# A change to a kernel

A Trainium2 kernel in raw Bass. Each change is traced through the code before it is run; then its result is given, and at the end why.

## The inputs

From the reference program:

~~~python
D_MODEL = 1024
BATCH = 1
SEQ = 1024
DEPTH = 1
RET_HEADS = 4
RET_HEAD_DIM = 128
RET_WIDTH = RET_HEADS * RET_HEAD_DIM
RET_CHUNK = 128
SWA_Q_HEADS = 8
SWA_KV_HEADS = 2
SWA_HEAD_DIM = 64
SWA_WIDTH = SWA_Q_HEADS * SWA_HEAD_DIM
SWA_KV_WIDTH = SWA_KV_HEADS * SWA_HEAD_DIM
WINDOW = 128
MIX_WIDTH = RET_WIDTH + SWA_WIDTH
IN_COLS = 4 * RET_WIDTH + SWA_WIDTH + 2 * SWA_KV_WIDTH
ROPE_THETA = 10000.0
PEER_HEADS = 8
PEER_N_KEYS = 128
PEER_N_EXPERTS = PEER_N_KEYS * PEER_N_KEYS
PEER_QUERY_DIM = 256
PEER_HALF = PEER_QUERY_DIM // 2
PEER_TOPK = 16
PEER_TOKEN_BLOCK = 128
LN_EPS = 1e-5
GN_EPS = 1e-6
ALPHA = (2.0 * DEPTH) ** 0.25
BETA = (8.0 * DEPTH) ** -0.25
NEG_INF = -1e30
kernel_name = "hymba_retnet_swa_peer_deepnorm"
_drawn_inputs = setup_inputs
def setup_inputs(seed: int = 0) -> dict:
    key = jax.random.key(seed)
    ks = jax.random.split(key, 13)
    f32 = jnp.float32
    col_scale = jnp.concatenate([
        jnp.ones((2 * RET_WIDTH,), f32),
        jnp.full((RET_WIDTH,), BETA, f32),
        jnp.ones((RET_WIDTH,), f32),
        jnp.ones((SWA_WIDTH + SWA_KV_WIDTH,), f32),
        jnp.full((SWA_KV_WIDTH,), BETA, f32),
    ])
    x = jax.random.normal(ks[0], (BATCH, SEQ, D_MODEL), f32)
    w_in = jax.random.normal(ks[1], (DEPTH, D_MODEL, IN_COLS), f32) * (D_MODEL ** -0.5) * col_scale
    ret_gn_w = 1.0 + 0.02 * jax.random.normal(ks[2], (DEPTH, RET_WIDTH), f32)
    swa_sinks = 0.5 * jax.random.normal(ks[3], (DEPTH, SWA_Q_HEADS), f32)
    w_out = jax.random.normal(ks[4], (DEPTH, MIX_WIDTH, D_MODEL), f32) * (MIX_WIDTH ** -0.5) * BETA
    ln1_w = 1.0 + 0.02 * jax.random.normal(ks[5], (DEPTH, D_MODEL), f32)
    ln1_b = 0.02 * jax.random.normal(ks[6], (DEPTH, D_MODEL), f32)
    w_pq = jax.random.normal(ks[7], (DEPTH, D_MODEL, PEER_HEADS * PEER_QUERY_DIM), f32) * (D_MODEL ** -0.5)
    peer_sub_keys = jax.random.normal(ks[8], (DEPTH, PEER_HEADS, 2, PEER_N_KEYS, PEER_HALF), f32) * (PEER_HALF ** -0.5)
    peer_u = jax.random.normal(ks[9], (DEPTH, PEER_N_EXPERTS, D_MODEL), f32) * (D_MODEL ** -0.5) * BETA
    peer_v = jax.random.normal(ks[10], (DEPTH, PEER_N_EXPERTS, D_MODEL), f32) * BETA
    ln2_w = 1.0 + 0.02 * jax.random.normal(ks[11], (DEPTH, D_MODEL), f32)
    ln2_b = 0.02 * jax.random.normal(ks[12], (DEPTH, D_MODEL), f32)
    return {"x": x, "w_in": w_in, "ret_gn_w": ret_gn_w, "swa_sinks": swa_sinks, "w_out": w_out,
            "ln1_w": ln1_w, "ln1_b": ln1_b, "w_pq": w_pq, "peer_sub_keys": peer_sub_keys,
            "peer_u": peer_u, "peer_v": peer_v, "ln2_w": ln2_w, "ln2_b": ln2_b}
def setup_inputs(seed=0):
    import zlib
    import numpy as np
    out = dict(_drawn_inputs(seed))
    spreads = {}
    factors = {'ret_gn_w': 5.7, 'swa_sinks': 8.0, 'ln2_w': 2.829, 'ln2_b': 2.887}
    for name, (base, spread) in spreads.items():
        noise = np.random.default_rng([zlib.crc32(name.encode()), seed]).standard_normal(out[name].shape)
        drawn = base * np.exp(spread * noise) if base else spread * noise
        out[name] = __import__('jax').numpy.asarray(drawn.astype(out[name].dtype))
    for name, factor in factors.items():
        out[name] = (out[name] * factor).astype(out[name].dtype)
    return out
~~~

## The kernel

This version passes the check below. Parts that the changes do not touch are left out, as marked.

~~~python
from contextlib import ExitStack
import itertools
import numpy as np
import concourse.bass as bass
from concourse import mybir
F32 = mybir.dt.float32
F32R = mybir.dt.float32r
U32 = mybir.dt.uint32
ACT = mybir.ActivationFunctionType
ALU = mybir.AluOpType
AX = mybir.AxisListType
P = 128
D = 1024
T = 1024
KT = D // P
TB = T // P
RH, RD = 4, 128
RW = RH * RD
QH, KVH, SD = 8, 2, 64
G = QH // KVH
SW, SKV = QH * SD, KVH * SD
COLS = 4 * RW + SW + 2 * SKV
ALPHA = 2.0 ** 0.25
LN_EPS, GN_EPS = 1e-5, 1e-6
PH, NK, TOPK = 8, 128, 16
PAIRS = 2 * PH
NEG = -1e30
LOWEST = -3.0e38
GROUP = 4
GT = 32
NG = NK // GROUP
GB = 2
XU = 64
DB = TB - GB
DT = DB * P
UB = 3
ZB = TB - UB
ZT = ZB * P
def bc(ap, axis, n):
    v = ap.unsqueeze(axis)
    shape = list(v.shape)
    shape[axis] = n
    return v.to_broadcast(shape)
def wait(eng, sem, value):
    if not isinstance(value, int) or value > 0:
        eng.wait_ge(sem, value)
def turns(eng, n, turn, last=1):
    turn(0)
    with eng.Fori(1, n - last) as i:
        turn(i)
    for i in range(n - last, n):
        turn(i)
class Chain:
    def __init__(self, eng, sem):
        self.eng, self.sem, self.n = eng, sem, 0
    def link(self, ins):
        self.n += 1
        ins.then_inc(self.sem, 1)
        self.eng.wait_ge(self.sem, self.n)
    def restart(self):
        self.eng.wait_ge(self.sem, self.n)
        self.eng.sem_clear(self.sem)
        self.n = 0
def memory(nc, ctx):
    def sb(name, shape, dt=F32):
        return ctx.enter_context(nc.sbuf_tensor(name, shape, dt))
    def bank(name):
        return ctx.enter_context(nc.psum_tensor(name, [P, 512], F32))
    def sem(name):
        return ctx.enter_context(nc.semaphore(name))
    return sb, bank, sem
def carve_late(room, *shapes):
    ends = list(itertools.accumulate([int(np.prod(shape)) for shape in shapes], initial=0))
    return [part(room.late[:, a:b], shape) for a, b, shape in zip(ends, ends[1:], shapes)]
def part(piece, shape):
    names = "abc"[:len(shape)]
    return piece.rearrange(f"p ({' '.join(names)}) -> p {' '.join(names)}", **dict(zip(names, shape)))
def project(nc, d, room):
    chunks = [("rot", 0, 512), ("rot", 512, 512), ("copy", 1024, 512), ("silu", 1536, 512),
              ("rot64", 2048, 512), ("kv", 2560, 256)]
    NB = 4
    OUT = 3
    WAVE = 3
    HALF = T // 2
    with ExitStack() as ctx:
        sb, bank, sem = memory(nc, ctx)
# ... lines 87 to 107 left out
        def finished(n):
            return (res_act, sum(by_act[:n + 1])) if by_act[n] else (res_dve, n + 1 - sum(by_act[:n + 1]))
# ... lines 110 to 171 left out
                def split_w(c, k):
                    w = chunks[c][2]
                    act.wait_ge(w_here[k], 16 * (c + 1))
                    if c >= 2:
                        act.wait_ge(tile_done, TB * (c - 1))
                    nc.scalar.activation(w_hi[:, c % 2, k, 0:w], w_raw[:, k, 0:w], ACT.Copy).then_inc(w_his, 1)
# ... lines 178 to 194 left out
            def _(pool):
                for c, (_, _, w) in enumerate(chunks):
                    for k in range(KT):
                        pool.wait_ge(w_his, c * KT + k + 1)
                        nc.gpsimd.tensor_tensor(w_lo[:, c % 2, k, 0:w], w_raw[:, k, 0:w],
                                                w_hi[:, c % 2, k, 0:w].bitcast(F32), ALU.subtract).then_inc(w_los, 1)
# ... lines 201 to 203 left out
                def rotate(src, out, cos, sin, heads, half):
                    n = heads * 2 * half
                    s4 = src.rearrange("p (h a f) -> p h a f", h=heads, a=2)
                    c4 = t_cos[:, 0:n].rearrange("p (h a f) -> p h a f", h=heads, a=2)
                    n4 = t_sin[:, 0:n].rearrange("p (h a f) -> p h a f", h=heads, a=2)
                    o4 = out.rearrange("p (h a f) -> p h a f", h=heads, a=2)
                    cosb = bc(bc(cos, 1, 2), 1, heads)
                    sinb = bc(bc(sin, 1, 2), 1, heads)
                    nc.vector.tensor_tensor(c4, s4, cosb, ALU.mult)
                    chain.link(nc.vector.tensor_tensor(n4, s4, sinb, ALU.mult))
                    chain.link(nc.vector.tensor_tensor(o4[:, :, 0], c4[:, :, 0], n4[:, :, 1], ALU.subtract))
                    return nc.vector.tensor_tensor(o4[:, :, 1], c4[:, :, 1], n4[:, :, 0], ALU.add)
# ... lines 216 to 244 left out
        sb, _, sem = memory(nc, ctx)
# ... lines 246 to 258 left out
        self.picked_g, self.z_rows = self.carve(UB, PH * TOPK), self.carve(UB, PH * TOPK)
# ... lines 260 to 278 left out
    def carve(self, *shape):
        n = int(np.prod(shape))
        piece = self.room[:, self.taken:self.taken + n]
        self.taken += n
        return part(piece, shape)
def attend(nc, d, hT_hi, hT_lo, room, spent):
    with ExitStack() as ctx:
        sb, bank, sem = memory(nc, ctx)
# ... lines 287 to 310 left out
        RQ, RK, SQ, SK = b[3], b[4], b[5], b[0]
        RS, Y, KV = b[4], b[5], b[4]
        PV, YT, MIX, HT = b[0], b[1:3], b[6:8], b[6:8]
# ... lines 314 to 332 left out
        def parts(i):
            return not (isinstance(i, int) and i == TB), not (isinstance(i, int) and i == 0)
        with nc.Block() as block:
# ... lines 336 to 339 left out
                def load_qk(i):
                    for c in (slice(0, 2 * RW), slice(4 * RW, COLS - SKV)):
                        sp.dma_start(pj[:, c], proj[i][:, c]).then_inc(qk_here, 16)
                def load_v(i):
                    for c in (slice(2 * RW, 4 * RW), slice(COLS - SKV, COLS)):
                        sp.dma_start(pj[:, c], proj[i][:, c]).then_inc(v_here, 16)
                def load_wo(k):
                    sp.dma_start(wo_raw[k % 4][:], d["w_out"][:, k]).then_inc(wo_here[k % 4], 16)
# ... lines 348 to 383 left out
                def project_out(i, a):
                    c = slice(a * 512, (a + 1) * 512)
                    for k in range(KT):
                        nc.tensor.matmul(MIX[a][:], yT_hi[:, k], wo_hi[:, k, c], start=(k == 0), stop=False)
                        nc.tensor.matmul(MIX[a][:], yT_hi[:, k], wo_lo[:, k, c], start=False, stop=False)
                        last = nc.tensor.matmul(MIX[a][:], yT_lo[:, k], wo_hi[:, k, c],
                                                start=False, stop=(k == KT - 1))
                    last.then_inc(mixed, 1)
# ... lines 392 to 477 left out
                def split_wo(ks):
                    for k in ks:
                        act.wait_ge(wo_here[k % 4], 16 * (k // 4 + 1))
                        nc.scalar.activation(wo_hi[:, k], wo_raw[k % 4][:], ACT.Copy).then_inc(wo_his, 1)
# ... lines 482 to 513 left out
            def _(pool):
                def split_wo(ks):
                    for k in ks:
                        pool.wait_ge(wo_his, k + 1)
                        nc.gpsimd.tensor_tensor(wo_lo[:, k], wo_raw[k % 4][:], wo_hi[:, k].bitcast(F32),
                                                ALU.subtract).then_inc(wo_los, 1)
                def turn(i):
# ... lines 521 to 537 left out
                    if back:
                        pool.wait_ge(lvar_here, i)
                        nc.gpsimd.tensor_tensor(l_rstd[:], l_var[:], minus_half[:, 0:1], ALU.pow).then_inc(lrstd_here, 1)
                    if front:
                        pool.wait_ge(var_here, i + 1)
                        nc.gpsimd.tensor_tensor(gn_rstd[:], gn_var[:], minus_half[:], ALU.pow).then_inc(rstd_here, 1)
                        if not back:
                            split_wo(range(4, KT))
                            pool.wait_ge(norm_here, 48)
                nc.gpsimd.memset(minus_half[:], -0.5).then_inc(own_pool, 1)
                pool.wait_ge(own_pool, 1)
                for past in spent:
                    pool.sem_clear(past)
                pool.wait_ge(const_here, 16 * 5)
                turns(pool, TB + 1, turn)
            @block.vector
            def _(v):
                chain = Chain(v, own)
                link = chain.link
                def turn(i):
                    front, back = parts(i)
                    if front:
                        wait(v, kept, i)
                        v.wait_ge(qkT, 4 * i + 2)
                        nc.vector.tensor_copy(rkT[:].rearrange("p h t -> p (h t)"), RK[:]).then_inc(q_evac_v, 1)
# ... lines 563 to 648 left out
class TopK:
    KEPT = [(0, 2, 16), (2, 2, 8), (4, 4, 4), (8, 8, 2)]
# ... lines 651 to 668 left out
    def top16(self, link, values, left, out, index):
        nc = self.nc
        link(nc.vector.max(out[:, 0:8], values))
        nc.vector.max_index(index[:, 0:8], out[:, 0:8], values)
        link(nc.vector.match_replace(left, out[:, 0:8], values, LOWEST))
        link(nc.vector.max(out[:, 8:16], left))
        link(nc.vector.max_index(index[:, 8:16], out[:, 8:16], left))
    def side(self, link, p, b, h, scores):
        self.top16(link, scores, self.s_left[:, p], self.top[:, p], self.top_i[:, b % 2, p, h])
# ... lines 678 to 691 left out
    def gaps(self, b):
        best = self.best[:, b % 2]
        return self.nc.vector.tensor_tensor(self.gap[:, b % 2], best, bc(best[:, :, 0], 2, TOPK), ALU.subtract)
# ... lines 695 to 711 left out
    def match(self, link, at):
        nc = self.nc
        rows = self.ab[:, :, at:at + 2].rearrange("p a h k -> p a (h k)")
        link(nc.vector.tensor_tensor(self.pick[:], bc(rows, 3, TOPK),
                                     bc(bc(self.places[:], 1, 2 * TOPK), 1, 2), ALU.is_equal))
# ... lines 717 to 731 left out
    def exp(self, b):
        return self.nc.scalar.activation(self.gap_e[:, b % 2], self.gap[:, b % 2], ACT.Exp)
    def gates(self, link, b):
        nc = self.nc
        link(nc.vector.tensor_reduce(self.gap_sum[:], self.gap_e[:, b % 2], AX.X, ALU.add))
        link(nc.vector.reciprocal(self.gap_r[:], self.gap_sum[:]))
        link(nc.vector.tensor_tensor(self.found[:, b % 2, 2], self.gap_e[:, b % 2], bc(self.gap_r[:], 2, TOPK), ALU.mult))
class ExpertTiles:
    def __init__(self, nc, ctx, room):
        sb, _, sem = memory(nc, ctx)
        self.ident, self.iota = room.ident, room.iota
        self.h_own = room.carve(D)
# ... lines 744 to 752 left out
    def hi(self, e):
        self.nc.scalar.activation(self.u_hi[e][:], self.u_raw[e][:], ACT.Copy).then_inc(self.u_hi_in[e], 1)
    def lo(self, e):
        self.nc.gpsimd.tensor_tensor(self.u_lo[e][:], self.u_raw[e][:], self.u_hi[e][:].bitcast(F32),
                                     ALU.subtract).then_inc(self.u_lo_in[e], 1)
def score(nc, d, hT_hi, hT_lo, tk, tiles, ahead):
    HT = T // 2
    with ExitStack() as ctx:
        sb, bank, sem = memory(nc, ctx)
# ... lines 762 to 776 left out
        with nc.Block() as block:
            @block.sync
            def _(sp):
                def load(h):
                    for p in range(2):
                        wait(sp, w_los, 2 * h - 1 + p)
                        sp.dma_start(w_raw[p], d["w_pq"][2 * h + p]).then_inc(w_here[p], 16)
                sp.dma_start(keysT[:], d["keysT"]).then_inc(keys_here, 16)
# ... lines 785 to 792 left out
            def _(pe):
                def query(h, p, a):
                    if a == 0:
                        pe.wait_ge(w_los, 2 * h + p + 1)
                    c = slice(a * HT, (a + 1) * HT)
                    for k in range(KT):
                        nc.tensor.matmul(q_ps[p][a][:], w_hi[p][:, k], hT_hi[:, k, c], start=(k == 0), stop=False)
                        nc.tensor.matmul(q_ps[p][a][:], w_hi[p][:, k], hT_lo[:, k, c], start=False, stop=False)
                        last = nc.tensor.matmul(q_ps[p][a][:], w_lo[p][:, k], hT_hi[:, k, c],
                                                start=False, stop=(k == KT - 1))
                    last.then_inc(q_done, 1)
                def scores(h, p):
                    for a in range(2):
                        pe.wait_ge(q_act, 4 * h + 2 * p + a + 1)
                        wait(pe, s_act, 4 * h)
                        for n in range(4):
                            tb = 4 * a + n
                            last = nc.tensor.matmul(s_ps[p][a][:, n * P:(n + 1) * P], qT[p][:, tb * P:(tb + 1) * P],
                                                    keysT[:, bass.ds(2 * h + p, 1), :].rearrange("p a k -> p (a k)"),
                                                    start=True, stop=True)
                        last.then_inc(s_done, 1)
                def turn(h):
                    query(h, 0, 0)
                    query(h, 0, 1)
                    query(h, 1, 0)
                    if isinstance(h, int) and h == 0:
                        pe.wait_ge(keys_here, 16)
                    scores(h, 0)
                    query(h, 1, 1)
                    scores(h, 1)
                turns(pe, PH, turn)
            @block.scalar
            def _(act):
                def split_w(h, p):
                    act.wait_ge(w_here[p], 16 * h + 16)
                    wait(act, q_done, 4 * h - 2 + 2 * p)
                    nc.scalar.activation(w_hi[p][:], w_raw[p], ACT.Copy).then_inc(w_his, 1)
                def query(h, p, a):
                    act.wait_ge(q_done, 4 * h + 2 * p + a + 1)
                    nc.scalar.activation(qT[p][:, a * HT:(a + 1) * HT], q_ps[p][a][:], ACT.Copy).then_inc(q_act, 1)
                def scores(h, p, a):
                    act.wait_ge(s_done, 4 * h + 2 * p + a + 1)
                    wait(act, s_stored, 16 * h)
                    wait(act, s_taken, h)
                    nc.scalar.activation(s_out[:, 4 * a:4 * a + 4, p], s_ps[p][a][:].rearrange("p (t k) -> p t k", k=NK),
                                         ACT.Copy).then_inc(s_act, 1)
                def turn(h):
                    last = isinstance(h, int) and h == PH - 1
# ... lines 841 to 861 left out
            @block.gpsimd
            def _(pool):
                pool.wait_ge(tiles.u_hi_in[0], 1)
                tiles.lo(0)
            @block.vector
# ... lines 867 to 869 left out
                def split_w(h, p):
                    v.wait_ge(w_his, 2 * h + p + 1)
                    nc.vector.tensor_tensor(w_lo[p][:], w_raw[p], w_hi[p][:].bitcast(F32),
                                            ALU.subtract).then_inc(w_los, 1)
                def search(h, b):
                    for p in range(2):
                        tk.side(link, p, b, h, tk.s_cp[:, b, p])
                    tk.pairs(link, b, h)
                    if h % 2:
                        tk.decode(link, b, h - 1, 2)
                        tk.match(link, 0)
                        tk.weigh(link, b, h // 2)
# ... lines 882 to 900 left out
def experts_in(nc, d, hT_hi, hT_lo, tk, tiles, ahead):
    CUT = ZT - 2 * P
    Q = PH // 2
    RING, EARLY = 6, 4
    PIECES = [(kind, h) for h in range(PH) for kind in (0, 1, "pairs")]
# ... lines 906 to 908 left out
    TOPK_SLOTS = 28
    DOTS = UB * PH * TOPK - XU
    SLOTS = 32
    PER_TURN = [34, 40, 34, 34, 34, 34, 62, 48]
    GATE_SLOTS = [SLOTS - 2] * (DB - 1) + [21]
    GATE_BLOCKS = list(range(UB, TB)) + list(range(GB, UB))
    DOT_BLOCKS = [0] + list(range(GB, UB)) + list(range(1, GB))
    FIRST = TB - DB
    PRODUCTS_AT = [28, 28, 29, 29, 30, 31][:ZB]
    with ExitStack() as ctx:
        sb, bank, sem = memory(nc, ctx)
# ... lines 920 to 926 left out
        rows_in = ahead.rows + ahead.v_raw
        rows_in = rows_in + [sb(f"u_rows{i}", [P, D]) for i in range(RING - len(rows_in))]
        h_own = tiles.h_own
        z_first, z_rest = [bank(f"z_first{e}") for e in range(2)], bank("z_rest")
        z_ps = [[z_first[e][:, 0:CUT], z_rest[:, e * 2 * P:(e + 1) * 2 * P]] for e in range(2)]
        h_ps = ctx.enter_context(nc.psum_tensor("h_ps", [P, D], F32))
        g_ps = [ctx.enter_context(nc.psum_tensor(f"g_ps{g}", [P, 4, NK], F32)) for g in range(2)]
        near = ctx.enter_context(nc.psum_tensor("near", [P, 512], F32))
# ... lines 935 to 943 left out
        hot_in = [sem(f"hot_in{g}") for g in range(2)]
        hot_g_in = [sem(f"hot_g_in{g}") for g in range(2)]
        g_done = [sem(f"g_done{g}") for g in range(2)]
        g_read = [sem(f"g_read{g}") for g in range(2)]
        g_stored = [sem(f"g_stored{b}") for b in range(2)]
        picked_in, h_here, h_taken = sem("picked_in"), sem("h_own_here"), sem("h_own_taken")
        late_gelu = sem("late_gelu")
        row_here = [sem(f"u_row_here{i}") for i in range(RING)]
        row_used = sem("u_row_used")
        own = sem("own_dve4")
        def own_rows(s, k):
            first, end = 8 if s == 0 else 0, 3 * SLOTS // 4 if s == TB - 1 else SLOTS
            n = end - first
            at = [sum(PER_TURN[:s]) + PER_TURN[s] * min(max(j - first, 0), n) // n for j in (k, k + 1)]
            return range(at[0], at[1])
        def pieces_at(k):
            n = len(PIECES)
            return PIECES[n * k // TOPK_SLOTS:n * (k + 1) // TOPK_SLOTS] if k < TOPK_SLOTS else []
        def steps_at(s, k):
            if s < FIRST or k < 1:
                return range(0)
            n, first = GATE_SLOTS[s - FIRST], SLOTS * (s - FIRST)
            k = min(k - 1, n)
            return range(first + SLOTS * k // n, first + SLOTS * min(k + 1, n) // n)
        def chunk(gm):
            return Q * (GATE_BLOCKS[gm // Q] - GB) + gm % Q
        LAST = GATE_BLOCKS[-1] - GB
        last_chunks = slice(Q * LAST, Q * LAST + Q)
        other_chunks = slice(0, Q * LAST) if LAST else slice(Q, Q * DB)
        with nc.Block() as block:
            @block.sync
            def _(sp):
                scores = d["scores"].rearrange("n h p k -> (n h) p k")
                gates = d["gates"].rearrange("c e i t -> e c (i t)")
                sp.wait_ge(ahead.h_out, 16 * TB)
                sp.dma_start(h_own[:], d["h"][DOT_BLOCKS[0]]).then_inc(h_here, 16)
                sp.wait_ge(ahead.s_stored, 16 * PH)
                moved = 1
                for m in range(Q * TB):
                    for j in range(2):
                        if m < Q * (TB - 2):
                            x = 2 * (m % 2) + j
                            wait(sp, s_taken[x], m // 2)
                            sp.dma_start(s_in[x][:], scores[2 * m + j + 2 * PH].rearrange(
                                "p (a k) -> p a k", a=2)).then_inc(s_here[x], 16)
                        for e in range(2):
                            if 2 * m + j:
                                sp.wait_ge(u_lo_in[e], 2 * m + j)
                                sp.dma_start(u_raw[e][:], d["uT"][4 * m + 2 * j + e]).then_inc(u_here[e], 16)
                    if moved < UB and own_rows(m // Q, m % Q * 8).start > PH * TOPK * (moved - 1):
                        sp.wait_ge(h_taken, moved)
                        sp.dma_start(h_own[:], d["h"][DOT_BLOCKS[moved]]).then_inc(h_here, 16)
                        moved += 1
                    n = m - Q * (TB - 1)
                    if n == 0:
                        sp.wait_ge(found_in, TB - 2)
                        sp.wait_ge(h_taken, UB)
                        for e in range(2):
                            sp.wait_ge(z_stored[e], 16 * 2)
                        sp.dma_start(ahead.z_in[:], d["z"].rearrange("n e t -> e n t")[:, 0:GROUP]).then_inc(ahead.z_here, 16)
                    elif n == 1:
                        for b in range(2):
                            sp.wait_ge(g_stored[b], 16 * Q * (DB - 1) // 2)
                        sp.dma_start(ahead.g_in[:, other_chunks], gates[:, other_chunks, 0:GROUP * GT]
                                     ).then_inc(ahead.g_here, 16)
                    elif n == 3:
                        sp.wait_ge(row_used, DOTS)
                        for e in range(2):
                            sp.dma_start(ahead.v_raw[e][:], d["v"][e]).then_inc(ahead.v_here[e], 16)
                        for b in range(2):
                            sp.wait_ge(g_stored[b], 16 * Q * DB // 2)
                        sp.dma_start(ahead.g_in[:, last_chunks], gates[:, last_chunks, 0:GROUP * GT]
                                     ).then_inc(ahead.g_here, 16)
                        for e in range(2):
                            sp.wait_ge(z_stored[e], 16 * 4)
                        sp.dma_start(ahead.g_in1[:], gates[:, :, GROUP * GT:2 * GROUP * GT]).then_inc(ahead.z1_here, 16)
# ... lines 1020 to 1024 left out
            def _(pe):
                pe.wait_ge(const_here, 16)
                def z_half(tile, a):
                    e, i = tile % 2, tile // 2
                    if a == 0:
                        pe.wait_ge(u_lo_in[e], i + 1)
                        wait(pe, z_read[e], 2 * i)
                    else:
                        wait(pe, z_read[1 - e], 2 * ((tile + 1) // 2))
                    cols = slice(UB * P, UB * P + CUT) if a == 0 else slice(UB * P + CUT, T)
                    o = z_ps[e][a]
# ... lines 1036 to 1040 left out
                def gates(step):
                    g = step % 2
                    pe.wait_ge(hot_g_in[g], step // 2 + 1)
                    wait(pe, g_read[g], step // 2)
                    for t in range(4):
                        last = nc.tensor.matmul(g_ps[g][:, t], hot[g][:, 1, t], hot1_g[g][:, t], start=True, stop=True)
                    last.then_inc(g_done[g], 1)
                for s in range(TB):
                    for k in range(SLOTS):
# ... lines 1050 to 1052 left out
                        if k == 0 and s >= FIRST:
                            b = GATE_BLOCKS[s - FIRST]
                            pe.wait_ge(found_in, b - 1 if b >= UB else TB - 1)
                            wait(pe, g_read[0], SLOTS // 2 * (s - FIRST))
                            for n in range(3):
                                src = tk.found[:, b % 2, n].rearrange("p h k -> p (h k)") if b >= UB else kept[:, n]
# ... lines 1059 to 1061 left out
            def _(act):
                def split_u(tile):
                    e, i = tile % 2, tile // 2
                    act.wait_ge(u_here[e], 16 * (i + 1))
                    wait(act, z_done[e], 2 * i)
                    tiles.hi(e)
                def scale_hot(step):
                    g, t0 = step % 2, 4 * (step % SLOTS)
                    act.wait_ge(hot_in[g], step // 2 + 1)
                    for t in range(4):
                        last = nc.scalar.activation(hot1_g[g][:, t], hot[g][:, 0, t], ACT.Copy,
                                                    scale=gT[:, t0 + t:t0 + t + 1])
                    last.then_inc(hot_g_in[g], 1)
                def take_gates(step):
                    g, gm, n = step % 2, step // 8, step % 8
                    b = gm % 2
                    act.wait_ge(g_done[g], step // 2 + 1)
                    if n == 0:
                        wait(act, g_stored[b], 16 * (gm // 2))
                    nc.scalar.activation(g_sb[b][:, :, 4 * n:4 * n + 4].rearrange("p i t -> p t i"), g_ps[g][:],
                                         ACT.Copy).then_inc(g_read[g], 1)
                    if n == 7:
                        act.wait_ge(g_read[0], 4 * gm + 4)
                        act.wait_ge(g_read[1], 4 * gm + 4)
                        act.dma_start(d["gates"][chunk(gm)], g_sb[b][:]).then_inc(g_stored[b], 16)
                for s in range(TB):
                    for k in range(SLOTS):
                        tile, a = s * SLOTS // 2 + k // 2, k % 2
                        e, i = tile % 2, tile // 2
                        if a == 0 and tile < NK - 1:
                            split_u(tile + 1)
                        act.wait_ge(z_done[e], 2 * i + a + 1)
                        if a == 0:
                            wait(act, z_stored[e], 16 * i)
                        c = slice(0, CUT) if a == 0 else slice(CUT, ZT)
                        nc.scalar.activation(z_sb[e][:, c], z_ps[e][a], ACT.Gelu).then_inc(z_read[e], 1)
# ... lines 1098 to 1101 left out
                            act.wait_ge(gaps, 1)
                            tk.exp(0).then_inc(exps, 1)
                        if s < TB - 2 and k == TOPK_SLOTS - 1:
                            act.wait_ge(gaps, s + 3 if s else 2)
                            tk.exp(s + 2).then_inc(exps, 1)
                        if s == 0 and k == SLOTS - 1:
                            act.wait_ge(gaps, 3)
                            tk.exp(1).then_inc(exps, 1)
                        if UB > GB and s == TB - 2 and k == SLOTS - 6:
                            act.wait_ge(row_used, 2 * PH * TOPK)
                            nc.scalar.activation(kept[:, 2], ahead.z_rows[:, GB], ACT.Gelu).then_inc(late_gelu, 1)
                        for step in steps_at(s, k):
                            scale_hot(step)
                        for step in steps_at(s, k - 1):
                            take_gates(step)
                for e in range(2):
                    act.wait_ge(z_stored[e], 16 * NK // 2)
                    act.wait_ge(g_stored[e], 16 * Q * DB // 2)
            @block.gpsimd
            def _(pool):
                def split_u(tile):
                    e, i = tile % 2, tile // 2
                    pool.wait_ge(u_hi_in[e], i + 1)
                    tiles.lo(e)
                def gather(i):
                    b, slot, r = DOT_BLOCKS[i // (PH * TOPK)], i % (PH * TOPK), i % RING
                    if slot == 0:
                        pool.wait_ge(picked_in, i // (PH * TOPK) + 1)
                    wait(pool, row_used, i - RING + 1)
                    nc.gpsimd.indirect_dma_start(
                        out=rows_in[r][:], out_offset=None, in_=d["u"],
                        in_offset=bass.IndirectOffsetOnAxis(ap=ahead.picked[:, b, slot:slot + 1], axis=0)
                    ).then_inc(row_here[r], 16)
                for s in range(TB):
                    for k in range(SLOTS):
                        tile = s * SLOTS // 2 + k // 2
                        if k % 2 == 0 and tile < NK - 1:
                            split_u(tile + 1)
                        if s == 0 and k == 4:
                            pool.wait_ge(ahead.s_stored, 16 * PH)
                        if s == 0 and 4 <= k < 4 + EARLY:
                            gather(k - 4)
                        for i in own_rows(s, k):
                            if i + EARLY < DOTS:
                                gather(i + EARLY)
            @block.vector
            def _(v):
                chain = Chain(v, own)
# ... lines 1150 to 1153 left out
                def keep_picked(b):
                    found = tk.found[:, b % 2].rearrange("p a h k -> p a (h k)")
                    nc.vector.tensor_copy(ahead.picked_g[:, b], found[:, 2])
                    if b >= GB:
                        nc.vector.tensor_copy(kept[:, 0:2], found[:, 0:2])
                    link(nc.vector.scalar_tensor_tensor(ahead.picked[:, b], found[:, 0], float(NK), found[:, 1],
                                                        ALU.mult, ALU.add))
                    nc.vector.engine_nop().then_inc(picked_in, 1)
# ... lines 1162 to 1179 left out
                            nc.vector.engine_nop().then_inc(s_taken[x], 1)
                def make_hot(step):
                    g, t0 = step % 2, 4 * (step % SLOTS)
                    wait(v, g_done[g], step // 2)
                    nc.vector.tensor_tensor(hot[g][:], bc(bc(iota_ps, 1, 4), 1, 2), bc(iT[:, :, t0:t0 + 4], 3, NK),
                                            ALU.is_equal).then_inc(hot_in[g], 1)
                def dot(i):
                    b, slot, r = DOT_BLOCKS[i // (PH * TOPK)], i % (PH * TOPK), i % RING
                    v.wait_ge(row_here[r], 16 * (i // RING + 1))
                    wait(v, row_used, i)
                    if slot == 0:
                        v.wait_ge(h_here, 16 * (i // (PH * TOPK) + 1))
                        link(nc.vector.tensor_copy(h_ps[:], h_own[:]))
                        nc.vector.engine_nop().then_inc(h_taken, 1)
                    nc.vector.tensor_tensor_reduce(rows_in[r][:], rows_in[r][:], h_ps[:], 1.0, 0.0, ALU.mult, ALU.add,
                                                   ahead.z_rows[:, b, slot:slot + 1]).then_inc(row_used, 1)
                def first_product(t):
                    c = slice(t * P, (t + 1) * P)
                    v.wait_ge(ahead.g_here, 32)
                    v.wait_ge(ahead.z_here, 16)
                    zs = ahead.z_in[:, :, c].rearrange("p i (c t) -> p i c t", t=GT)
                    gs = ahead.g_in[:, Q * (t + UB - GB):Q * (t + UB - GB) + Q].rearrange("p c (i t) -> p i c t", t=GT)
                    nc.vector.tensor_tensor(zs, zs, gs, ALU.mult).then_inc(ahead.prod_in, 1)
                def last_head(b, n):
                    if n < 2:
                        tk.side(link, n, b, PH - 1, tk.s_cp[:, b, n])
                    elif n == 2:
                        tk.pairs(link, b, PH - 1, near)
                        tk.gaps(b).then_inc(gaps, 1)
                        tk.decode(link, b, PH - 2, 2, near)
                    else:
                        tk.match(link, 0)
                        tk.weigh(link, b, Q - 1, near)
# ... lines 1213 to 1217 left out
                for s in range(TB):
                    for k in range(SLOTS):
# ... lines 1220 to 1232 left out
                                    keep_picked(s + 2)
                                nc.vector.engine_nop().then_inc(found_in, 1)
                            if s == 0 and k >= TOPK_SLOTS:
                                last_head(1, k - TOPK_SLOTS)
                            if s == 1 and k == 0:
                                v.wait_ge(exps, 3)
                                tk.gates(link, 1)
                                keep_picked(1)
                        for i in own_rows(s, k):
                            dot(i)
                        if UB > GB and s == TB - 2 and k == SLOTS - 2:
                            v.wait_ge(late_gelu, 1)
                            link(nc.vector.tensor_tensor(kept[:, 2], kept[:, 2], ahead.picked_g[:, GB], ALU.mult))
                            nc.vector.engine_nop().then_inc(found_in, 1)
                        if s == TB - 1:
                            for t in range(ZB):
                                if PRODUCTS_AT[t] == k:
                                    first_product(t)
                        if k % 8 == 7:
                            chain.restart()
def experts_out(nc, d, ahead):
    RING, EARLY = 4, 3
    SLOTS = PH * TOPK
    DOT, PLAIN = SLOTS - XU, XU
    items = [item for n in range(XU) for item in (("v", 0, n), ("u", 1, DOT + n))]
    items += [("v", 0, n) for n in range(PLAIN, SLOTS)] + [("v", 1, n) for n in range(SLOTS)]
    ROWS = len(items)
    of_block = [[i for i, (table, b, _) in enumerate(items) if table == "v" and b == own] for own in range(GB)]
    dots = [i for i, (table, _, _) in enumerate(items) if table == "u"]
    with ExitStack() as ctx:
        sb, bank, sem = memory(nc, ctx)
# ... lines 1264 to 1269 left out
        rows_in = ahead.rows + [sb("v_rows", [P, D])] + ahead.late_rows
# ... lines 1271 to 1285 left out
        row_here = [sem(f"v_row_here{i}") for i in range(RING)]
        row_used = sem("v_row_used")
# ... lines 1288 to 1290 left out
        BANKS = 2 * DB
        SKIP = UB - GB
        HELD = (0, DB - 1)
        CYCLED = list(range(1, DB - 1))
        LAST = len(CYCLED) - 1
        def order(r):
            if r == 0:
                return [HELD[0], *CYCLED[:2], HELD[1], *CYCLED[2:]]
            return [HELD[0], *(CYCLED[::-1] if r % 2 else CYCLED), HELD[1]]
        def run(r, s):
            return LAST * r + (LAST - CYCLED.index(s) if r % 2 else CYCLED.index(s))
        def banks(r, s):
            first = 2 * HELD.index(s) if s in HELD else 4 + 2 * (run(r, s) % 2)
            return y_ps[first:first + 2]
        def opens(r, s):
            return r == 0 or (s not in HELD and run(r, s) > LAST * r)
        def closes(r, s):
            return r == NG - 1 or (s not in HELD and run(r, s) < LAST * (r + 1))
        def raw(r, i):
            return ahead.late_rows[i - 2] if r == 0 and i >= 2 else v_raw[i % 2]
        def made(r):
            return order(max(r - 1, 0))
        def tokens(s):
            return slice(s * P, (s + 1) * P)
        def z_cols(s):
            return slice((s - SKIP) * P, (s - SKIP + 1) * P)
        def gate_view(r, s):
            return g_in[r % 2][:, 4 * s:4 * s + 4].rearrange("p c (i t) -> p i c t", t=GT)
        def z_view(r, s):
            return z_in[r % 2][:, :, z_cols(s)].rearrange("p i (c t) -> p i c t", t=GT)
        def a_view(a, s):
            return a[:, :, tokens(s)].rearrange("p i (c t) -> p i c t", t=GT)
        def rows_of(r):
            return range(ROWS * max(r - 2, 0) // (NG - 3), ROWS * max(r - 1, 0) // (NG - 3)) if r < NG - 1 else range(0)
        DOTS_DONE = next(r for r in range(NG) if rows_of(r).stop > dots[-1])
        def spread(r, s):
            mine = rows_of(r)
            at = [len(mine) * k // DB for k in (s, s + 1)]
            return mine[at[0]:at[1]]
        finish_order = list(range(GB)) + [GB + s for s in order(NG - 1)]
        with nc.Block() as block:
            @block.sync
            def _(sp):
                def load_z(r):
                    p = r % 2
                    sp.dma_start(z_in[p][:], d["z"].rearrange("(r i) e t -> r e i t", i=GROUP)[r]).then_inc(z_here[p], 16)
                    sp.dma_start(g_in[p][:], d["gates"].rearrange("c e (r i) t -> r e c (i t)", i=GROUP)[r]).then_inc(
                        z_here[p], 16)
                def load_v(r):
                    for i in range(GROUP):
                        wait(sp, v_lo_in[i % 2], 1 if r == 1 and i < 2 else 2 * r + i // 2)
                        sp.dma_start(v_raw[i % 2][:], d["v"][GROUP * r + i]).then_inc(v_here[i % 2], 16)
                def load_h(blocks, here):
                    sp.dma_start(y[:, blocks], d["h"].rearrange("n p c -> p n c")[:, blocks]).then_inc(here, 16)
# ... lines 1345 to 1360 left out
            def _(pe):
# ... lines 1362 to 1381 left out
                for r in range(NG):
                    for s in order(r)[0 if r else 4:]:
                        pe.wait_ge(a_lo_in, DB * r + made(r).index(s) + 1)
                        for a in range(2):
                            if s not in HELD and opens(r, s):
                                wait(pe, y_read, 2 * run(r, s) + a - 3)
                            turn(r, s, a, range(GROUP))
            @block.scalar
            def _(act):
                def hi(r, s):
                    n = made(r).index(s)
                    if s >= SKIP:
                        act.wait_ge(prod_in, ZB * r + (n if r else s) - SKIP + 1)
                    elif r == 0:
                        act.wait_ge(ahead.g_here, 32)
                    wait(act, y_done, BANKS * (r - 1) + 2 * n + 2)
                    nc.scalar.activation(a_view(a_hi, s), (z_view if s >= SKIP else gate_view)(r, s), ACT.Copy
                                         ).then_inc(a_hi_in, 1)
                def split_v(r, i):
                    if r == 0 and i >= 2:
                        act.wait_ge(ahead.late_v_here[i % 2], 16)
                    else:
                        act.wait_ge(v_here[i % 2], 16 * (2 * r + i // 2 if r else 1))
                    nc.scalar.activation(v_hi[r % 2][:, i], raw(r, i)[:], ACT.Copy).then_inc(v_hi_in[i % 2], 1)
                split_v(0, 0)
                hi(0, made(0)[0])
# ... lines 1408 to 1412 left out
                for s in made(0)[4:]:
                    hi(0, s)
                nc.scalar.activation(a_rows[:, 0], ahead.z_rows[:, 0], ACT.Gelu).then_inc(rows_gelu[0], 1)
                for r in range(1, NG):
                    p = r % 2
                    act.wait_ge(z_here[p], 32 * ((r + 1) // 2))
                    wait(act, y_done, BANKS * (r - 1))
                    for n, s in enumerate(made(r)):
                        if n < GROUP:
# ... lines 1422 to 1425 left out
                    if r == DOTS_DONE + 1:
                        act.wait_ge(row_used, dots[-1] + 1)
                        nc.scalar.activation(a_rows[:, 1], ahead.z_rows[:, 1], ACT.Gelu).then_inc(rows_gelu[1], 1)
            @block.gpsimd
            def _(pool):
                def gather(i):
                    table, b, slot = items[i]
                    wait(pool, row_used, i - RING + 1)
                    nc.gpsimd.indirect_dma_start(
                        out=rows_in[i % RING][:], out_offset=None,
                        in_=d["u"] if table == "u" else d["v"].rearrange("a b c -> (a b) c"),
                        in_offset=bass.IndirectOffsetOnAxis(ap=ahead.picked[:, b, slot:slot + 1], axis=0)
                    ).then_inc(row_here[i % RING], 16)
                nc.gpsimd.memset(minus_half[:], -0.5).then_inc(own_pool, 1)
                for r in range(NG):
                    mine = rows_of(r)
                    if r == 0:
                        for k in range(EARLY):
                            if k == 2:
                                pool.wait_ge(v_lo_in[0], 2)
                                pool.wait_ge(v_lo_in[1], 2)
                            gather(k)
                    for k in mine:
                        if k + EARLY < ROWS:
                            gather(k + EARLY)
                pool.wait_ge(own_pool, 1)
                for n, s in enumerate(finish_order):
                    pool.wait_ge(var_in, n + 1)
                    nc.gpsimd.tensor_tensor(rstd[:, s:s + 1], var[:, s:s + 1], minus_half[:], ALU.pow
                                            ).then_inc(rstd_in, 1)
            @block.vector
            def _(v):
# ... lines 1458 to 1473 left out
                def start_block(b):
                    v.wait_ge(rows_gelu[b], 1)
                    link(nc.vector.tensor_tensor(a_rows[:, b], a_rows[:, b], ahead.picked_g[:, b], ALU.mult))
                    link(nc.vector.tensor_scalar(y[:, b], y[:, b], ALPHA, None, ALU.mult))
                def add_row(i):
                    _, b, slot = items[i]
                    v.wait_ge(row_here[i % RING], 16 * (i // RING + 1))
                    if slot:
                        v.wait_ge(row_used, of_block[b][slot - 1] + 1)
                    nc.vector.scalar_tensor_tensor(y[:, b], rows_in[i % RING][:], a_rows[:, b, slot:slot + 1], y[:, b],
                                                   ALU.mult, ALU.add).then_inc(row_used, 1)
                def dot_row(i):
                    _, b, slot = items[i]
                    rows = rows_in[i % RING][:]
                    v.wait_ge(row_here[i % RING], 16 * (i // RING + 1))
                    nc.vector.tensor_tensor_reduce(rows, rows, y[:, b], 1.0, 0.0, ALU.mult, ALU.add,
                                                   ahead.z_rows[:, b, slot:slot + 1]).then_inc(row_used, 1)
                def product(r, s):
                    v.wait_ge(z_here[r % 2], 32 * ((r + 1) // 2))
                    nc.vector.tensor_tensor(z_view(r, s), z_view(r, s), gate_view(r, s), ALU.mult).then_inc(prod_in, 1)
                def lo(r, s):
                    v.wait_ge(a_hi_in, DB * r + made(r).index(s) + 1)
                    nc.vector.tensor_tensor(a_view(a_lo, s), (z_view if s >= SKIP else gate_view)(r, s),
                                            a_view(a_hi, s).bitcast(F32), ALU.subtract).then_inc(a_lo_in, 1)
# ... lines 1498 to 1513 left out
                def split_v(r, i):
                    v.wait_ge(v_hi_in[i % 2], 2 * r + i // 2 + 1)
                    nc.vector.tensor_tensor(v_lo[r % 2][:, i], raw(r, i)[:], v_hi[r % 2][:, i].bitcast(F32),
                                            ALU.subtract).then_inc(v_lo_in[i % 2], 1)
# ... lines 1518 to 1526 left out
                for r in range(1, NG):
                    for n, s in enumerate(made(r)):
# ... lines 1529 to 1541 left out
                        for i in spread(r, n):
# ... lines 1543 to 1545 left out
                            if i == of_block[1][0]:
                                v.wait_ge(row_used, dots[-1] + 1)
                                start_block(1)
                            add_row(i)
                        if r == NG - 1 and 1 <= n <= GB:
                            v.wait_ge(row_used, of_block[n - 1][-1] + 1)
                            finish(n - 1)
                    lo(r, made(r)[-1])
# ... lines 1554 to 1560 left out
def build(nc, d):
    with ExitStack() as ctx:
        ahead = Ahead(nc, ctx)
        spent = project(nc, d, ahead)
        with ExitStack() as inner:
            hT_hi = inner.enter_context(nc.sbuf_tensor("hT_hi", [P, KT, T], F32R))
            hT_lo = inner.enter_context(nc.sbuf_tensor("hT_lo", [P, KT, T], F32R))
# ... lines 1568 to 1576 left out
    def rope(dim):
        inv = f(1.0) / (f(10000.0) ** (np.arange(0, dim, 2, dtype=f) / f(dim)))
        ang = pos[:, None] * inv[None, :]
        both = np.stack([np.cos(ang), np.sin(ang)], axis=1).astype(f)
        return np.ascontiguousarray(both.reshape(TB, P, 2, dim // 2).transpose(1, 0, 2, 3))
# ... lines 1582 to 1597 left out
def rows(a):
    return np.ascontiguousarray(np.broadcast_to(a, (P,) + a.shape))
def kernel(x, w_in, ret_gn_w, swa_sinks, w_out, ln1_w, ln1_b, w_pq, peer_sub_keys,
# ... lines 1601 to 1607 left out
    def slices(w):
        return np.ascontiguousarray(w.reshape(KT, P, -1).transpose(1, 0, 2))
# ... lines 1610 to 1628 left out
    d = {n: nc.dram_tensor(f"in_{n}", t.shape, F32, kind="ExternalInput").ap() for n, t in arrays.items()}
    for n, shape in (("proj", (T, COLS)), ("h", (TB, P, D)), ("scores", (TB, PH, P, 2 * NK)),
                     ("z", (NK, P, ZT)), ("gates", (DT // GT, P, NK, GT))):
        d[n] = nc.dram_tensor(n, shape, F32, kind="Internal").ap()
    d["out"] = nc.dram_tensor("out", (T, D), F32, kind="ExternalOutput").ap()
# ... lines 1634 to 1637 left out
~~~

## The check

Each version is built for the chip and then run in the instruction-level simulator with its race detector on. The run must end, and the outputs must be finite and agree with the reference within bounds. A version can fail by a data race, a semaphore race, a deadlock, NaN or inf, wrong values, a read of memory that it has not written, or a refusal by the build. The simulator fills memory that was never written with NaN and refuses most reads of bytes that still belong to an earlier tile.

## Change 1, to the kernel above

~~~diff
--- before.py
+++ after.py
@@ -950,12 +950,20 @@
         late_gelu = sem("late_gelu")
         row_here = [sem(f"u_row_here{i}") for i in range(RING)]
         row_used = sem("u_row_used")
+        products, summed = sem("pool_products"), sem("act_summed")
         own = sem("own_dve4")
         def own_rows(s, k):
             first, end = 8 if s == 0 else 0, 3 * SLOTS // 4 if s == TB - 1 else SLOTS
             n = end - first
             at = [sum(PER_TURN[:s]) + PER_TURN[s] * min(max(j - first, 0), n) // n for j in (k, k + 1)]
             return range(at[0], at[1])
+        def by_pool(i):
+            return i < sum(PER_TURN[:6]) and i % 5 == 3 and i % (PH * TOPK) < 104
+        def pool_before(i):
+            return sum(by_pool(j) for j in range(i))
+        def finished(eng, i):
+            wait(eng, row_used, i - pool_before(i))
+            wait(eng, summed, pool_before(i))
         def pieces_at(k):
             n = len(PIECES)
             return PIECES[n * k // TOPK_SLOTS:n * (k + 1) // TOPK_SLOTS] if k < TOPK_SLOTS else []
@@ -990,8 +998,9 @@
                             if 2 * m + j:
                                 sp.wait_ge(u_lo_in[e], 2 * m + j)
                                 sp.dma_start(u_raw[e][:], d["uT"][4 * m + 2 * j + e]).then_inc(u_here[e], 16)
-                    if moved < UB and own_rows(m // Q, m % Q * 8).start > PH * TOPK * (moved - 1):
+                    if moved < UB and own_rows(m // Q, m % Q * 8).start > PH * TOPK * moved - 16:
                         sp.wait_ge(h_taken, moved)
+                        sp.wait_ge(summed, pool_before(PH * TOPK * moved))
                         sp.dma_start(h_own[:], d["h"][DOT_BLOCKS[moved]]).then_inc(h_here, 16)
                         moved += 1
                     n = m - Q * (TB - 1)
@@ -1007,7 +1016,7 @@
                         sp.dma_start(ahead.g_in[:, other_chunks], gates[:, other_chunks, 0:GROUP * GT]
                                      ).then_inc(ahead.g_here, 16)
                     elif n == 3:
-                        sp.wait_ge(row_used, DOTS)
+                        finished(sp, DOTS)
                         for e in range(2):
                             sp.dma_start(ahead.v_raw[e][:], d["v"][e]).then_inc(ahead.v_here[e], 16)
                         for b in range(2):
@@ -1084,6 +1093,11 @@
                         act.wait_ge(g_read[0], 4 * gm + 4)
                         act.wait_ge(g_read[1], 4 * gm + 4)
                         act.dma_start(d["gates"][chunk(gm)], g_sb[b][:]).then_inc(g_stored[b], 16)
+                def sum_row(i):
+                    b, slot, r = DOT_BLOCKS[i // (PH * TOPK)], i % (PH * TOPK), i % RING
+                    act.wait_ge(products, pool_before(i) + 1)
+                    nc.scalar.activation(rows_in[r][:], rows_in[r][:], ACT.Copy,
+                                         accum_out=ahead.z_rows[:, b, slot:slot + 1]).then_inc(summed, 1)
                 for s in range(TB):
                     for k in range(SLOTS):
                         tile, a = s * SLOTS // 2 + k // 2, k % 2
@@ -1108,12 +1122,15 @@
                             act.wait_ge(gaps, 3)
                             tk.exp(1).then_inc(exps, 1)
                         if UB > GB and s == TB - 2 and k == SLOTS - 6:
-                            act.wait_ge(row_used, 2 * PH * TOPK)
+                            finished(act, 2 * PH * TOPK)
                             nc.scalar.activation(kept[:, 2], ahead.z_rows[:, GB], ACT.Gelu).then_inc(late_gelu, 1)
                         for step in steps_at(s, k):
                             scale_hot(step)
                         for step in steps_at(s, k - 1):
                             take_gates(step)
+                        for i in own_rows(s, k):
+                            if by_pool(i):
+                                sum_row(i)
                 for e in range(2):
                     act.wait_ge(z_stored[e], 16 * NK // 2)
                     act.wait_ge(g_stored[e], 16 * Q * DB // 2)
@@ -1127,16 +1144,24 @@
                     b, slot, r = DOT_BLOCKS[i // (PH * TOPK)], i % (PH * TOPK), i % RING
                     if slot == 0:
                         pool.wait_ge(picked_in, i // (PH * TOPK) + 1)
-                    wait(pool, row_used, i - RING + 1)
+                    finished(pool, max(i - RING + 1, 0))
                     nc.gpsimd.indirect_dma_start(
                         out=rows_in[r][:], out_offset=None, in_=d["u"],
                         in_offset=bass.IndirectOffsetOnAxis(ap=ahead.picked[:, b, slot:slot + 1], axis=0)
                     ).then_inc(row_here[r], 16)
+                def multiply_row(i):
+                    r = i % RING
+                    pool.wait_ge(row_here[r], 16 * (i // RING + 1))
+                    pool.wait_ge(h_here, 16 * (i // (PH * TOPK) + 1))
+                    nc.gpsimd.tensor_tensor(rows_in[r][:], rows_in[r][:], h_own[:], ALU.mult).then_inc(products, 1)
                 for s in range(TB):
                     for k in range(SLOTS):
                         tile = s * SLOTS // 2 + k // 2
                         if k % 2 == 0 and tile < NK - 1:
                             split_u(tile + 1)
+                        for i in own_rows(s, k):
+                            if by_pool(i):
+                                multiply_row(i)
                         if s == 0 and k == 4:
                             pool.wait_ge(ahead.s_stored, 16 * PH)
                         if s == 0 and 4 <= k < 4 + EARLY:
@@ -1186,7 +1211,7 @@
                 def dot(i):
                     b, slot, r = DOT_BLOCKS[i // (PH * TOPK)], i % (PH * TOPK), i % RING
                     v.wait_ge(row_here[r], 16 * (i // RING + 1))
-                    wait(v, row_used, i)
+                    wait(v, row_used, i - pool_before(i))
                     if slot == 0:
                         v.wait_ge(h_here, 16 * (i // (PH * TOPK) + 1))
                         link(nc.vector.tensor_copy(h_ps[:], h_own[:]))
@@ -1239,7 +1264,8 @@
                                 tk.gates(link, 1)
                                 keep_picked(1)
                         for i in own_rows(s, k):
-                            dot(i)
+                            if not by_pool(i):
+                                dot(i)
                         if UB > GB and s == TB - 2 and k == SLOTS - 2:
                             v.wait_ge(late_gelu, 1)
                             link(nc.vector.tensor_tensor(kept[:, 2], kept[:, 2], ahead.picked_g[:, GB], ALU.mult))
~~~

### Trace

1. The diff in order:
 - New semaphores `products` and `summed`, and helpers `by_pool`, `pool_before` and `finished`.
 - SP: the `h_own` reload moves to `.start > PH * TOPK * moved - 16` and gains a wait on `summed`; the `n == 3` wait becomes `finished(sp, DOTS)`.
 - ACT: new `sum_row`, reading and writing `rows_in[r]` with `accum_out` into a `z_rows` column, increments `summed`. The late Gelu waits `finished(act, 256)`.
 - Pool: `gather` waits through `finished`. New `multiply_row` computes `rows_in[r] * h_own` in place and increments `products`.
 - DVE: `dot` waits `row_used, i - pool_before(i)`, and is skipped where `by_pool(i)`.

2. Constants. `PH * TOPK` = 128, UB = 3, XU = 64, so DOTS = 320. `PER_TURN` sums to 34, 74, 108, 142, 176, 210, 272, 320, which agrees with DOTS. `by_pool` takes i < 210, i % 5 == 3, i % 128 < 104. Block 0 gives 3, 8, ..., 103, which is 21 rows. Block 1 runs from 128 to 209: 128 % 5 = 3, so the rows are 128, 133, ..., 208, which is 17 rows. `pool_before(128)` = 21 and `pool_before(256)` = `pool_before(320)` = 38.

3. Are the new operands legal? Pool multiplies SBUF by SBUF (`rows_in`, `h_own`), fp32. `h_ps` is PSUM, which the Trainium skill says GpSimd cannot access, and `multiply_row` avoids it by reading `h_own`. ACT Copy reads and writes SBUF, and the skill's ScalarE page gives the instruction an accumulator output. No space grows apart from two semaphores.

4. Does ring reuse hold? `gather(i)` fills slot i % 6 after `finished(pool, i - 5)`, meaning rows 0 to i-6 are done. For i = 9, `finished(4)` gives row_used >= 3 and summed >= 1: row 3 was summed on ACT and rows 0, 1, 2 were dotted. DVE increments are serialised by its own wait, for example row 4 waits row_used >= 3. Slot 3 is therefore free. The same counting holds at i = 134: `finished(129)` gives pool_before = 22, with row_used >= 107.

5. Is the product ordered against the gather and the sum? `multiply_row(3)` waits `row_here[3]` >= 16 and h_here >= 16. `sum_row(3)` waits `products` >= 1, and `sum_row(8)` waits 2. ACT and Pool both visit rows in ascending order. The ACT sum is the last toucher, and the next gather waits on `summed`. This closes on `act.wait_ge(products, pool_before(i) + 1)`.

6. Does the Pool wait for a row that it has not yet gathered? `gather(0..3)` runs at k = 4..7 of turn 0, and own rows begin at k = 8. A slot starting at row x has rows through x+3 gathered already, and no slot owns more than 2 rows. Row 3 and every later product row are in flight before their multiply. No self-block there.

7. First reload, moved = 1. In turn 3, `own_rows(3, k).start` is 108 + 34k//32: at k = 0 it is 108, and at k = 8 it is 116 > 112, so SP loads at m = 13. It needs h_taken >= 1 (the copy at `dot(0)`) and summed >= 21 (row 103, in turn 2). Both are met, since u tiles for slots up to 8m+5 are already requested. The load brings h_here to 32, well before row 128 near k = 18. Pool reads of `h_own` for block 0 are ordered before it by `summed`.

8. Row 128 is the first row of block 1. On Pool, `multiply_row(128)` waits h_here >= 32 and reads the new `h_own`, which is correct. On DVE the loop says `if not by_pool(i): dot(i)`, so with `by_pool(128)` true, `dot(128)` is never issued. What went with that call? Inside `dot`, `if slot == 0:` holds the h_here wait, the copy `h_own` to `h_ps`, and `nc.vector.engine_nop().then_inc(h_taken, 1)`. All of this is lost for block 1.

9. First consequence: `dot(129)` has slot 1, takes no h_here wait, and multiplies by `h_ps`, which still holds the block-0 tokens. Every DVE dot of block 1 gets the wrong h. The numbers are finite and well-defined, so this would only be an output error if the run ended.

10. Second consequence: the `h_taken` count. Increments come from `dot(0)` and `dot(256)` only. The reload for moved = 2 is tested in turn 6, where start is 210 + 62k//32: 210 at k = 0, 225 at k = 8, 241 at k = 16. 241 > 240, so it falls at m = 26. SP issues `sp.wait_ge(h_taken, 2)` there while the value is 1.

11. Can `dot(256)` supply the second increment? It is not by_pool (256 >= 210), so DVE runs it at k = 24 of turn 6. Its slot-0 branch first executes `v.wait_ge(h_here, 16 * 3)`, which is 48. `h_here` is 32 after two loads, and the third load stands directly behind SP's wait for h_taken >= 2. SP waits on DVE and DVE waits on SP. Even earlier, SP stops issuing uT loads after m = 26, so ACT and Pool halt at the split for tile 108, whose `u_here` never comes.

12. Might a left-out line increment `h_taken`? The passing code's three block starts match `sp.wait_ge(h_taken, UB)` with UB = 3, so the printed nop accounts for the whole count. After the change the total could be only 2, so that later wait would fail as well.

13. Remaining places. `finished(act, 256)` at turn 6, k = 26 wants row_used >= 218 and summed >= 38. Rows through 255 end at k = 23, so the count itself is consistent. The `n == 3` wait wants 282 and 38, which sum to 320, also consistent. `z_rows` columns are distinct per row. No race shows before m = 26: the `h_own` overwrite at m = 13 follows both the DVE copy and all Pool reads.

14. Weighing: the stale `h_ps` is certain but shows only as values at the end. The circular wait between SP (h_taken >= 2) and DVE (h_here >= 48) is certain on every schedule and stops the run in turn 6, before any output. The forecast is a deadlock.

Verdict before the run: it deadlocks (chance of passing: 2 in 100).

### Result

The version deadlocked.

~~~text
DeadlockException: Deadlock detected!
simulate(): machine quiescent with 7 timeline(s) still parked — deadlock:
  Core 0: ACT waits for SP, SP waits for DVE, DVE waits for PE, PE waits for ACT.
  The program has branches, so an instruction said to be still to come may never run.
  Core 0: ACT is stuck at I-14703 (EventSemaphore, just before kernel.py:754): u_here0 (Sem187) is 864 and must be >= 880. SP I-4655 (DMACopy, kernel.py:1000) would add 16, but comes 2 instructions after I-4652, where SP is stuck; 9 more instructions would add to it.
  Core 0: SP is stuck at I-4652 (EventSemaphore, just before kernel.py:1004): h_own_taken (Sem233) is 1 and must be >= 2. DVE I-20536 (ISA, kernel.py:1218) would add 1, but comes 3 instructions after I-20530, where DVE is stuck.
  Core 0: DVE is stuck at I-20530 (TensorTensor, kernel.py:1209): g_done0 (Sem225) is 75 and must be >= 76. PE I-11150 (Matmult, kernel.py:1055) would add 1, but comes 4 instructions after I-11146, where PE is stuck; 20 more instructions would add to it.
  Core 0: PE is stuck at I-11146 (EventSemaphore, just before kernel.py:1055): hot_g_in0 (Sem223) is 75 and must be >= 76. ACT I-14712 (Activation, kernel.py:1081) would add 1, but comes 7 instructions after I-14703, where ACT is stuck; 20 more instructions would add to it.
  Core 0: PL is stuck at I-16834 (TensorTensor, kernel.py:756): u_hi_in0 (Sem189) is 54 and must be >= 55. ACT I-14704 (Activation, kernel.py:754) would add 1, but comes 1 instruction after I-14703, where ACT is stuck; 9 more instructions would add to it.
~~~

## Trying a fix

Steps 8, 10 and 11 found it: `h_own_taken` is 1 against 2 because `by_pool(128)` skips `dot(128)`. `u_here0` at 864 against 880 is tile 108 from step 11; DVE parks earlier, at `g_done0`. Slot 0 must stay on DVE, which also restores the copy to `h_ps`.

~~~diff
--- before.py
+++ after.py
@@ -959,5 +959,5 @@
             return range(at[0], at[1])
         def by_pool(i):
-            return i < sum(PER_TURN[:6]) and i % 5 == 3 and i % (PH * TOPK) < 104
+            return i < sum(PER_TURN[:6]) and i % 5 == 3 and 0 < i % (PH * TOPK) < 104
         def pool_before(i):
             return sum(by_pool(j) for j in range(i))
~~~

Row 128 goes back to DVE, so `h_taken` reaches 2 before m = 26 and 3 at `dot(256)`. Pool keeps 21 + 16 = 37 rows; every wait derives from `pool_before`, and `finished(sp, DOTS)` wants 283 and 37, which sum to 320. The open risk is what the deadlock hid: turn 7, the tail waits, and whether the accumulated sums from ACT give the right values. Chance of passing: 88 in 100.

The patched version passed the check.

The pass confirms that the run ends with correct values, turn 7, the tail waits and ACT's sums included; it was not run on a chip. The patch cures the fault and gives up only row 128 on the Pool, leaving 37 rows. "Slot 0 must stay on DVE" is too strong: its branch could be issued apart from `dot`. "every wait derives from `pool_before`" is false: the `h_taken`, `h_here`, `row_here` and `picked_in` waits do not.

## Why change 1 failed

The deciding rule comes from the code: a wait whose increment cannot be reached never passes. A chip would hang as well, since nothing in the cycle is a checker's rule. Before the change `dot` ran for each row, so each block start brought its `h_here` wait, its copy to `h_ps` and its `h_taken` increment.

The trace in hindsight. Steps 8 and 10 decided it: the slot-0 branch is lost, and SP waits for a second `h_taken`.

The printed cycle runs through ACT, PE and DVE's `g_done0` wait, with `dot(256)` just behind; step 11 named ACT's halt but not the PE link. Steps 11 and 14 are wrong to make DVE's `h_here` >= 48 wait the other half of the cycle: DVE never reached it, since it had already stopped at `make_hot`'s `g_done0` wait, which depends on SP through PE and ACT.

Step 9's stale `h_ps` was never shown by a run; the patched version lacks it, because `dot(128)` copies again. Step 12 leaned partly on left-out lines, which the message's count of 1 supports.

To carry over. When some loop items move to another engine, check whether the skipped call also carries work for a special index, such as a block's first-row wait, copy or increment, and recount that semaphore for each block.
